# A change to a kernel

A Trainium2 kernel in raw Bass. Each change is traced through the code before it is run; then its result is given, and at the end why.

## The inputs

From the reference program:

~~~python
D_MODEL = 1024
BATCH = 1
SEQ = 256
DEPTH = 2
POOL_WINDOWS = (2, 4, 8, 16)
POOL_GROUPS = len(POOL_WINDOWS)
POOL_GROUP_DIM = D_MODEL // POOL_GROUPS
POOL_WIDTH = POOL_GROUPS * POOL_GROUP_DIM
ATTN_GROUPS = ((128, 1), (512, 4), (2048, 16))
HEADS_PER_GROUP = 4
N_HEADS = HEADS_PER_GROUP * len(ATTN_GROUPS)
HEAD_DIM = D_MODEL // 8
ATTN_WIDTH = N_HEADS * HEAD_DIM
ATTN_OUT = HEADS_PER_GROUP * HEAD_DIM
Q_BLOCK = 64
NEG_INF = -1e30
N_BUCKETS = 32
MAX_DISTANCE = 1024
D_FF = ((8 * D_MODEL // 3 + 255) // 256) * 256
CONV_WIDTH = 3
EPS = 1e-6
SPLITS = [int(s) for s in np.cumsum([POOL_WIDTH, ATTN_WIDTH, ATTN_WIDTH, ATTN_WIDTH, D_MODEL])]
IN_WIDTH = POOL_WIDTH + 3 * ATTN_WIDTH + 2 * D_MODEL
N_EVEN = (DEPTH + 1) // 2
N_ODD = DEPTH // 2
HGRN_DIM = D_MODEL // 2
HGRN_HEAD_DIM = 128
HGRN_HEADS = HGRN_DIM // HGRN_HEAD_DIM
HGRN_CHUNK = 64
S5_DIM = D_MODEL - HGRN_DIM
S5_GROUP = 16
S5_GROUPS = S5_DIM // S5_GROUP
S5_STATE = 64
S5_DT_MIN = 1e-3
def setup_inputs(seed=0):
    out = dict(first_inputs(seed))
    for name, value in second_inputs(seed + 1).items():
        if name != "x":
            out[name + "_2"] = value
    return out
def setup_inputs(seed=0):
    import zlib
    import numpy as np
    out = dict(_drawn_inputs(seed))
    spreads = {}
    factors = {'pool_scale': 2.943,
     'conv_b': 5.437,
     'norm_mix_g_2': 2.71,
     'norm_ffn_g_2': 2.87,
     'final_norm_g_2': 8.29,
     'hgrn_norm_g_2': 6.321,
     's5_a_re_2': 64.0,
     's5_a_im_2': 32.088,
     's5_log_dt_2': 31.768,
     's5_b_re_2': 43.904,
     's5_b_im_2': 45.08,
     's5_c_re_2': 44.056,
     's5_c_im_2': 44.656,
     's5_b_glu_2': 8.0,
     'mla_q_norm_g_2': 8.0,
     'mla_kv_norm_g_2': 8.0,
     'ffn_conv_b_2': 4.167}
    for name, (base, spread) in spreads.items():
        noise = np.random.default_rng([zlib.crc32(name.encode()), seed]).standard_normal(out[name].shape)
        drawn = base * np.exp(spread * noise) if base else spread * noise
        out[name] = __import__('jax').numpy.asarray(drawn.astype(out[name].dtype))
    for name, factor in factors.items():
        out[name] = (out[name] * factor).astype(out[name].dtype)
    return out
~~~

## The kernel

This version passes the check below. Parts that the changes do not touch are left out, as marked.

~~~python
from contextlib import ExitStack
import concourse.bass as bass
from concourse import mybir
import numpy as np
F32 = mybir.dt.float32
F32R = mybir.dt.float32r
I32 = mybir.dt.int32
ACT = mybir.ActivationFunctionType
ALU = mybir.AluOpType
AX = mybir.AxisListType
P = 128
S = 256
ST = S // P
D = 1024
DC = D // P
DH = 128
SLOTS = 4
# ... lines 18 to 28 left out
CLASS = 4
NC = S // CLASS
PADT = 8
# ... lines 32 to 36 left out
BANK = 512
# ... lines 38 to 44 left out
MH = 8
# ... lines 46 to 51 left out
    def __init__(self, kind, n, ncol, kc, tiles, banks, start=True, stop=True, halves=False, fixed=None):
        self.kind, self.n, self.ncol, self.kc, self.tiles, self.banks = kind, n, ncol, kc, tiles, banks
# ... lines 54 to 59 left out
def ttiles(cols, kc, x0=0):
    return [(t * cols, "t", [(c, x0 + c) for c in range(kc)], 0, cols, t) for t in range(ST)]
def make_plan():
    plan = []
    def ffn(n):
        for j in range(PAIRS):
            plan.append(Block("up_a", n, 256, DC, htiles(256, DC), 2, halves=True))
            plan.append(Block("up_g", n, 256, DC, htiles(256, DC), 2, halves=True))
        for j in range(4):
            for k, (c0, kc) in enumerate(((0, 8), (8, 8), (16, 6))):
                plan.append(Block("down", n, 256, kc, htiles(256, kc, c0), 2, k == 0, k == 2, True))
    for layer in range(2):
        for kind in "vqkug":
            if kind == "v":
                for j in range(6):
                    plan.append(Block("v", layer, 512, 4, ttiles(512, 4, 4 * (j % 2)), 2, j % 2 == 0, j % 2 == 1))
                continue
            if kind in "qk":
                plan += [Block(kind, layer, 256, DC, htiles(256, DC), 2, halves=True) for _ in range(6)]
                continue
            plan += [Block(kind, layer, 256, DC, ftiles(256, DC), 1) for _ in range({"u": 4, "g": 6}[kind])]
        pool = [((2 * g + t) * S, "f", [(2 * g + c, 2 * g + c) for c in range(2)], t * P, P, 0)
                for g in range(4) for t in range(2)]
        plan.append(Block("pool", layer, 256, DC, pool, 0))
        plan += [Block("g", layer, 256, DC, ftiles(256, DC), 1) for _ in range(2)]
        plan += [Block("wb", layer, 512, 4, ftiles(512, 4), 2) for _ in range(2)]
        plan += [Block("wa", layer, 256, DC, ftiles(256, DC), 1) for _ in range(4)]
        plan += [Block("wo", layer, 256, DC, ftiles(256, DC), 1) for _ in range(4)]
        ffn(layer)
    for kind in ("eu", "eu", "ef", "ef", "eq", "eq", "ei", "ei", "eg", "eg", "glu"):
        if kind == "glu":
            plan.append(Block("glu", 0, 512, 4, ftiles(512, 4, 4), 2))
        else:
            plan.append(Block(kind, 0, 256, DC, ttiles(256, DC) if kind == "ei" else ftiles(256, DC), 1))
    plan += [Block("eo", 0, 512, 4, ftiles(512, 4, 4 if j < 2 else 0), 2, j < 2, j >= 2, fixed=2 * (j % 2))
             for j in range(4)]
    ffn(2)
    plan += [Block("mp", 0, 256, DC, ftiles(256, DC), 1) for _ in range(3)]
# ... lines 98 to 104 stand in the diff
    for b in plan:
        b.freed = 0
        if b.start and b.banks:
            free = (0, 2, 6) if b.halves else {1: (0, 1, 2), 2: (0, 2), 4: (0,)}[b.banks]
            bank = min(free, key=lambda k: max(last[k:k + b.banks])) if b.fixed is None else b.fixed
            b.freed = max(last[bank:bank + b.banks])
# ... lines 111 to 117 left out
    return plan
PLAN = make_plan()
OFFSETS = [0]
for _b in PLAN:
    OFFSETS.append(OFFSETS[-1] + _b.used)
def last(kind, n=0):
    return max(i for i, b in enumerate(PLAN) if b.kind == kind and b.n == n)
def first(kind, n=0):
    return next(i for i, b in enumerate(PLAN) if b.kind == kind and b.n == n)
def at(kind, j, n=0):
    return [i for i, b in enumerate(PLAN) if b.kind == kind and b.n == n][j]
BETWEEN = {0: ("uq", 2), 1: ("uv", 1), 2: ("uq", 3)}
# ... lines 130 to 139 left out
CONSTS = (("ident", P), ("rotate", P), ("causal", P), ("inv_count", 4 * S), ("freq", 1), ("chunk_causal", CH))
CCOL, NCONST = {}, 0
# ... lines 142 to 144 left out
class Side:
    def __init__(self, eng, own):
        self.eng, self.own, self.given, self.taken, self.last = eng, own, {}, {}, None
    def give(self, ins, sem=None):
        sem = sem or self.own
        ins.then_inc(sem, 1)
        self.given[sem.name] = self.given.get(sem.name, 0) + 1
        self.last = (sem, self.given[sem.name])
        return ins
# ... lines 154 to 156 left out
    def settle(self):
        self.eng.wait_ge(*self.last)
def two_blocks_kernel(nc, a):
    ctx = ExitStack()
    with ctx:
        base = [(nc.sbuf_base + 31) // 32 * 32]
        def region(size):
            at = base[0]
            base[0] += size
            return at
        def tile(name, at, shape, dt=F32):
            return nc.alloc_sbuf_tensor_at(name, shape, dt, offset=at)
        K = 1024
# ... lines 170 to 177 left out
        tmp = tile("tmp", at_tmp, [P, DC, S])
# ... lines 179 to 182 left out
        small = tile("small", region(256), [P, 64])
        rstd = tile("rstd", region(2080), [P, 2 * S + 2])
        gg = tile("gg", region(32), [P, DC])
        cos_r = tile("cos_r", region(K), [P, 1, S])
        sin_r = tile("sin_r", region(K), [P, 1, S])
# ... lines 188 to 212 left out
        xb_hi, xb_lo = xb_two[:, :, 0, :], xb_two[:, :, 1, :]
# ... lines 214 to 234 left out
        c6 = tile("c6", r_hid, [P, 6, S])
        qn = tile("qn", r_hid + 6 * K, [P, MH, S])
        rx = tile("rx", r_hid + 14 * K, [P, 4, S])
        kn = tile("kn", r_hid + 18 * K, [P, MH, S])
        v3 = tile("v3", r_hid + 26 * K, [P, ST, MH * DH])
        qr = tile("qr", r_hid + 34 * K, [P, 4, S])
# ... lines 241 to 258 left out
        tab_dram = nc.dram_tensor("bias_table", (SLOTS, P, CLASS * 2 * NC), F32, kind="Internal").ap()
        ctab_dram = nc.dram_tensor("class_table", (2 * SLOTS, P, 2 * NC), F32, kind="Internal").ap()
# ... lines 261 to 263 left out
        G = ctx.enter_context(nc.psum_tensor("gemm", [P, 4 * BANK], F32))
        A = ctx.enter_context(nc.psum_tensor("aux", [P, 4 * BANK], F32))
        ident = cst[:, CCOL["ident"]:CCOL["ident"] + P]
        rotate = cst[:, CCOL["rotate"]:CCOL["rotate"] + P]
        causal = cst[:, CCOL["causal"]:CCOL["causal"] + P]
        freq = cst[:, CCOL["freq"]:CCOL["freq"] + 1]
        ccausal = cst[:, CCOL["chunk_causal"]:CCOL["chunk_causal"] + CH].bitcast(I32)
        eps = small[:, 0:1]
# ... lines 272 to 278 stand in the diff
            at = (b.bank % 4) * BANK
            return (G if b.bank < 4 else A)[:, at:at + b.banks * BANK]
        def halves_of(p):
            p = p.rearrange("p (c q s) -> p c q s", c=2, q=2)
            return p[:, :, 0, :], p[:, :, 1, :]
        def by_class(x):
            return x.rearrange("p (m c) -> p c m", c=CLASS)
        def by_place(x):
# ... lines 287 to 292 stand in the diff
            return ctx.enter_context(nc.semaphore(name))
        par_in, cst_in = sem("par_in"), sem("cst_in")
        x_in = [sem(f"x_in{j}") for j in range(4)]
        par0_in = sem("par0_in")
        raw_half, hi_half, lo_half = ([sem(f"{n}{j}") for j in range(2)] for n in ("raw_half", "hi_half", "lo_half"))
# ... lines 298 to 304 left out
        read_out = sem("read_out")
# ... lines 306 to 316 left out
        lg_ready, exp_ready, prob_ready = sem("lg_ready"), sem("exp_ready"), sem("prob_ready")
# ... lines 318 to 321 left out
        conv_mid, conv_done, act_ready, act_scaled, y_hi, y_ready = (
            sem("conv_mid"), sem("conv_done"), sem("act_ready"), sem("act_scaled"), sem("y_hi"), sem("y_ready"))
        low_ready, x_scaled, gated_ready = sem("low_ready"), sem("x_scaled"), sem("gated_ready")
# ... lines 325 to 343 left out
        rot_ready, rope_ready = sem("rot_ready"), sem("rope_ready")
# ... lines 345 to 348 left out
        def _(sp):
            def load(dst, src, s):
                sp.dma_start(dst, src).then_inc(s, 16)
# ... lines 352 to 385 left out
            def load_bias(c):
# ... lines 387 to 391 left out
                for k in range(CLASS):
                    at = (k - c) % CLASS * n + NC - (k < c)
                    src = bass.AP(tab_dram.tensor, at, [[CLASS * n - 1, NC], [P * CLASS * n, SLOTS], [1, NC]])
                    load(bm[rows, q, :, k * NC:(k + 1) * NC], src, bm_in)
                for k in range(2):
                    g = (k + c) % 2
                    src = bass.AP(ctab_dram.tensor, g * SLOTS * P * n + NC, [[n - 1, NC], [P * n, SLOTS], [1, NC]])
# ... lines 399 to 427 left out
        def _(pe):
            me = Side(pe, None)
            def gemm(i, hi, lo, chunks_at=(), dst=G, middle=False):
                b = PLAN[i]
                wh = w_hi[i % SPL][:, 0:b.used].rearrange("p (c n) -> p c n", c=b.kc)
                wl = w_lo[i % RAW][:, 0:b.used].rearrange("p (c n) -> p c n", c=b.kc)
                if i < 2:
                    pe.wait_ge(lo_half[i], 1)
                else:
                    pe.wait_ge(w_lo_ready, i + 1)
                if b.freed:
                    pe.wait_ge(read_out, b.freed)
                todo = dict(chunks_at)
                mm = None
                parts = [range(len(b.tiles[0][2]))]
                if 6 in todo and b.kc == DC:
                    parts = [range(0, 6), range(6, 8)]
                if i < 2:
                    parts = [range(0, 2), range(2, 4)]
                for part in parts:
                    if i < 2 and part[0] == 2:
                        pe.wait_ge(w_lo_ready, i + 1)
                    for at, (off, kind, pairs, c0, n, t) in enumerate(b.tiles):
                        o = (b.bank * BANK if b.banks else 0) + off
                        for k in part:
                            wc, xc = pairs[k]
                            if xc in todo:
                                me.take(*todo.pop(xc))
                            fresh = b.start and k == 0 and (off % BANK == 0 or b.stop and len(parts) == 1)
                            end = b.stop and k == len(pairs) - 1
                            if kind == "f":
                                out = dst[:, o:o + S]
                                two = [(wh[:, wc, c0:c0 + P], hi[:, xc, :]), (wh[:, wc, c0:c0 + P], lo[:, xc, :]),
                                       (wl[:, wc, c0:c0 + P], hi[:, xc, :])]
                            else:
                                out = dst[:, o:o + n]
                                tok = slice(t * P, (t + 1) * P)
                                two = [(hi[:, xc, tok], wh[:, wc, c0:c0 + n]), (hi[:, xc, tok], wl[:, wc, c0:c0 + n]),
                                       (lo[:, xc, tok], wh[:, wc, c0:c0 + n])]
                            for m, (lhs, rhs) in enumerate(two):
                                mm = pe.matmul(out, lhs, rhs, start=fresh and m == 0, stop=end and m == 2,
                                               skip_group_check=True)
                        if middle and at == 1:
                            me.give(mm, pair_done)
                me.give(mm, mm_done)
            def gemm_halves(i, both, chunks_at=()):
# ... lines 474 to 477 left out
                if b.freed:
                    pe.wait_ge(read_out, b.freed)
# ... lines 480 to 574 left out
            def mixer(layer):
                i = first("v", layer)
                for j in range(18):
# ... lines 578 to 589 left out
                    if layer == 0 and j in (3, 5):
                        if j == 3:
                            pe.wait_ge(hot_ready, 1)
                            me.take(relb_ready)
                            pe.wait_ge(read_out, PLAN[i + 1].out)
# ... lines 595 to 624 left out
            def s5_within(g):
                if g == 0:
# ... lines 627 to 629 left out
                    pe.matmul(A[:, 0:BANK], ident, s5_d.rearrange("p g d n -> p (g d n)"), start=True, stop=False,
                              skip_group_check=True)
                m = None
                for d in range(T5):
                    o = (4 * g + d) * 32
                    for part in range(2):
                        for q in range(4):
                            m = pe.matmul(A[32 * q:32 * q + 32, o:o + 32], s5_v[:, part, g, T5 - 1 - d, q, :],
                                          s5_bc[:, part, 4 * g + q, :], start=False, stop=part == 1,
                                          skip_group_check=True, tile_position=(0, 32 * q))
# ... lines 640 to 658 left out
            def s5_state_inputs():
                m = None
                for g in range(4):
                    for part in range(2):
                        o = (2 * g + part) * NK
                        for c in range(T5):
                            for q in range(4):
                                rows = slice(32 * q, 32 * q + 32)
                                m = pe.matmul(A[:, q * BANK + o:q * BANK + o + NK], s5_w[rows, part, g, c, :],
                                              up[rows, g, c, :], start=c == 0, stop=c == T5 - 1,
                                              skip_group_check=True, tile_position=(32 * q, 0))
# ... lines 670 to 676 left out
            def s5_from_states(groups):
# ... lines 678 to 681 left out
                for g in groups:
                    for c in range(T5):
                        o = g * S + c * NK
                        for part in range(2):
                            for q in range(4):
                                m = pe.matmul(A[32 * q:32 * q + 32, o + 1:o + NK], s5_cw[:, part, 4 * g + q, c, :],
                                              s5_t[2 * part][:, 4 * g + q, 0:NK - 1], start=False, stop=part == 1,
                                              skip_group_check=True, tile_position=(0, 32 * q))
# ... lines 690 to 705 left out
            def chunk_state(n):
                if n == 0:
                    me.take(ket_ready)
                    pe.wait_ge(read_out, PLAN[first("ei") + 1].out)
# ... lines 710 to 730 left out
            def heads_squared():
                me.take(sq_ready)
                m = None
                for c in range(4):
                    m = pe.matmul(A[32 * c:32 * c + 32, 2 * BANK:2 * BANK + S], ones[:, 0:32], tmp[:, c, :],
                                  start=True, stop=True, skip_group_check=True, tile_position=(0, 32 * c))
                me.give(m, ms_ready)
            def spread_heads():
# ... lines 739 to 741 left out
                for c in range(4):
                    rows = slice(32 * c, 32 * c + 32)
                    m = pe.matmul(A[:, c * BANK:c * BANK + S], smask[rows, 0:P], dd[rows, 0:S],
                                  start=True, stop=True, skip_group_check=True, tile_position=(32 * c, 0))
                me.give(m, heads_spread)
            gemm(i, x_hi, x_lo, BY_PAIR)
# ... lines 748 to 750 left out
            gemm(i + 1, x_hi, x_lo)
            me.take(sums2_ready)
            sums_of_squares(sq2[0], 1, bank=1, ready=ms2_ready)
            for j in range(2, 4):
                gemm(i + j, x_hi, x_lo)
            me.take(up_ready)
            token_columns(G[:, 3 * BANK:3 * BANK + S])
            s5_state_inputs()
            gemm(i + 4, x_hi, x_lo)
            s5_from_inputs()
            for j in range(5, 8):
                gemm(i + j, x_hi, x_lo)
            s5_from_states((0, 1))
            gemm(i + 8, x_hi, x_lo)
            s5_from_states((2, 3))
            chunk_scores()
            gemm(i + 9, x_hi, x_lo)
# ... lines 768 to 770 left out
            gemm(first("glu"), xb_hi, xb_lo, {4: (x_ready, 1)})
# ... lines 772 to 774 left out
            gemm(ie, xb_hi, xb_lo, {4: (x_ready, 1)})
            spread_heads()
            gemm(ie + 1, xb_hi, xb_lo)
            gemm(ie + 2, xb_hi, xb_lo, {0: (x_ready, 1)}, middle=True)
            gemm(ie + 3, xb_hi, xb_lo, middle=True)
            ffn(2)
            def latent_sums(cs, o, tokens=None):
                me.take(sq_ready)
                m = None
                for c in cs:
                    m = pe.matmul(A[:, o:o + S], ones[:, :], sqm[:, c, :], start=c == cs[0], stop=c == cs[-1],
                                  skip_group_check=True)
                for t in range(ST if tokens is not None else 0):
                    for c in cs:
# ... lines 789 to 801 stand in the diff
                    norm()
                if j == 1:
                    latent_sums((0, 1), S, 2 * S)
# ... lines 805 to 817 stand in the diff
                    me.take(scores_read)
                b0 = (hd % 2) * BANK
                m = None
                for q in range(ST):
                    nk = (q + 1) * P
                    o = A[:, b0 + q * P:b0 + q * P + nk]
                    pe.matmul(o, qn[:, hd, q * P:(q + 1) * P], kn[:, hd, 0:nk], start=True, stop=False,
                              skip_group_check=True)
                    m = pe.matmul(o, qr[:, hd // 2, q * P:(q + 1) * P], kr[:, hd % 2, 0:nk], start=False,
                                  stop=True, skip_group_check=True)
                me.give(m, scores_ready)
            heads_before = me.taken.get(pv_read.name, 0)
            def head_read(hd):
                pe.wait_ge(pv_read, heads_before + hd + 1)
            def mo_chunk(c):
                head_read(c)
                for i in (first("mo"), first("mo") + 1):
                    b = PLAN[i]
                    wh = w_hi[i % SPL][:, 0:b.used].rearrange("p (c n) -> p c n", c=DC)
                    wl = w_lo[i % RAW][:, 0:b.used].rearrange("p (c n) -> p c n", c=DC)
                    if c == 0:
                        pe.wait_ge(w_lo_ready, i + 1)
                        pe.wait_ge(read_out, b.freed)
                    for t in range(2):
                        o, n = b.bank * BANK + t * S, slice(t * P, (t + 1) * P)
                        two = ((wh[:, c, n], x_hi[:, c, :]), (wh[:, c, n], x_lo[:, c, :]), (wl[:, c, n], x_hi[:, c, :]))
                        for m, (lhs, rhs) in enumerate(two):
                            mm = pe.matmul(G[:, o:o + S], lhs, rhs, start=c == 0 and t == 0 and m == 0,
                                           stop=c == DC - 1 and m == 2, skip_group_check=True)
                    if c == DC - 1:
                        me.give(mm, mm_done)
            m_scores(0)
            for j in range(MH + 2):
                if j in (1, 5):
                    me.take(rope_ready)
                if j == 2:
# ... lines 854 to 868 stand in the diff
                    if hd:
                        head_read(hd - 1)
                    if hd == 0:
                        me.take(rope_ready)
                    if hd == 4:
                        pe.wait_ge(read_out, PLAN[at("uv", 1)].out)
                    o = 3 * BANK
                    pe.matmul(A[:, o:o + S], v3[:, 0, hd * DH:(hd + 1) * DH], pm[:, 0:S], start=True, stop=False,
                              skip_group_check=True)
                    mm = pe.matmul(A[:, o + P:o + S], v3[:, 1, hd * DH:(hd + 1) * DH], pm[:, S:S + P], start=False,
                                   stop=True, skip_group_check=True)
# ... lines 880 to 888 left out
            for j in range(2, 4):
                gemm(first("mo") + j, x_hi, x_lo)
            ffn(3)
            sums_of_squares(tmp, DC, pairs=4)
        @block.scalar
        def _(act):
            me = Side(act, act_own)
            def split(i):
                if i >= N:
                    return
                n = PLAN[i].used
# ... lines 900 to 902 left out
                me.give(act.activation(w_hi[i % SPL][:, 0:n], raw[i % RAW][:, 0:n], ACT.Copy), w_hi_ready)
            def split_next(i):
                split(i + SPL)
# ... lines 906 to 908 left out
            def hi(dst, src, scale=1.0):
                me.take(x_f32)
                me.give(act.activation(dst, src, ACT.Copy, scale=scale), x_hi_ready)
            def root(outs):
                me.take(ms_ready)
                for k, (dst, off, width, count_) in enumerate(outs):
                    ins = act.activation(dst, A[:, off:off + width], ACT.Sqrt, bias=eps, scale=1.0 / count_)
                me.give(ins, rms_ready)
            def feed(j, g, xh=x_hi, x=h, sq=tmp, classes=False):
                for c in (2 * j, 2 * j + 1):
                    out, src = (by_place(xh[:, c, :]), in_fours(x[:, c, :])) if classes else (xh[:, c, :], x[:, c, :])
                    ins = act.activation(out, src, ACT.Copy, scale=g(c))
# ... lines 921 to 924 left out
            def feed_after(i, g, xh=x_hi, step=1, then=lambda k: None, classes=False, fed=lambda j: None):
                for j in range(4):
# ... lines 927 to 929 left out
                    act.wait_ge(read_out, PLAN[i + step * j + step - 1].out)
# ... lines 931 to 934 left out
            def psum(i):
                act.wait_ge(mm_done, i + 1)
                return out_banks(PLAN[i])
            def ffn(n, then, xh=x_hi):
# ... lines 939 to 947 left out
                for j in range(PAIRS):
# ... lines 949 to 958 left out
                    for t in range(2):
                        ins = act.activation(c[:, t, :], x[:, t, :], ACT.Identity, bias=vec(f"convb.{n}", 2 * j + t),
                                             scale=vec(f"conv{centre}.{n}", 2 * j + t))
# ... lines 962 to 976 left out
            def mixer(layer):
# ... lines 978 to 1010 left out
                for k in range(DC):
                    ins = act.activation(po_h[:, k, :], A[:, k * S:(k + 1) * S], ACT.Copy,
                                         scale=vec(f"pool_scale.{layer}", k))
# ... lines 1014 to 1081 left out
            def second_squares(j):
                if j >= 2:
                    act.wait_ge(pair2_added, j - 1)
                for c in range(2):
                    ins = act.activation(sq2[min(j, 1)][:, c, :], h[:, 2 * j + c, :], ACT.Square,
                                         scale=vec("norm_f", 2 * j + c))
# ... lines 1088 to 1112 left out
            def sigmoid_in(j):
                act.wait_ge(gate_in, 19 + j)
                me.give(act.activation(sgate[:, j * BANK:(j + 1) * BANK], fe[:, j * BANK:(j + 1) * BANK], ACT.Tanh,
                                       scale=0.5), gate_ready)
# ... lines 1117 to 1135 left out
            me.give(act.activation(tmp[:, 4:8, :].rearrange("p g (n c) -> p g n c", c=T5),
                                   A[:, 0:2 * BANK].rearrange("p (g c n) -> p g n c", g=4, c=T5), ACT.Gelu_apprx_tanh))
            me.settle()
            me.give(act.activation(xb_hi[:, 4:8, :], tmp[:, 4:8, :], ACT.Copy), x_hi_ready)
# ... lines 1140 to 1142 left out
            p = psum(ig)
            for k in range(4):
                ins = act.activation(z_second[:, k * S:(k + 1) * S], p[:, k * S:(k + 1) * S], ACT.Tanh, bias=hbglu[:, k:k + 1],
                                     scale=0.5)
            me.give(ins, gate_ready)
            split_next(ig)
            hi(xb_hi[:, 4:8, :], tmp[:, 4:8, :], 0.5)
            me.take(o_ready)
            me.give(act.activation(tmp[:, 0:4, :].rearrange("p c s -> p (c s)"), A[:, 0:2 * BANK], ACT.Square), sq_ready)
            root([(dd[:, 0:S], 2 * BANK, S, DH)])
            for c in range(4):
                ins = act.activation(key[:, c * S:(c + 1) * S], A[:, c * S:(c + 1) * S], ACT.Copy, scale=vec("hgrn_g", c))
# ... lines 1155 to 1157 left out
            hi(xb_hi[:, 0:4, :], tmp[:, 0:4, :])
            split_next(ie + 1)
            def feed_pair(j):
                if j % 2:
                    act.wait_ge(read_out, PLAN[ie + 2 + j // 2].out)
# ... lines 1163 to 1174 left out
            root([(rstd[:, 0:S], 0, S, D)])
            def latents(j, cs, name, c0):
                act.wait_ge(read_out, PLAN[i + j].out)
                for c in cs:
                    ins = act.activation(xb_hi[:, c, :], c6[:, c, :], ACT.Copy, scale=vec(name, c - c0))
                me.give(ins, x_hi_ready)
                k = cs[0] if cs[0] < 2 else cs[0] - 1
                return act.activation(sqm[:, k:k + len(cs), :], c6[:, cs[0]:cs[-1] + 1, :], ACT.Square)
            me.give(latents(0, (0, 1), "kv_g", 0), sq_ready)
            split_next(i + 1)
            latents(1, (3,), "q_g", 3)
            root([(rstd[:, S:2 * S + 2], S, S + 2, 256)])
            me.give(latents(2, (4, 5), "q_g", 3), sq_ready)
# ... lines 1188 to 1195 stand in the diff
                    me.take(rs_ready)
                    act.activation(l[:, 0:P], l[:, 0:P], ACT.Copy, scale=m_rs[k][:, 0:1])
                    me.give(act.activation(l[:, P:3 * P], l[:, P:3 * P], ACT.Copy, scale=m_rs[k][:, 1:2]), prob_ready)
                if j < MH:
                    me.take(lg_ready)
                    l = lm[:, j % 2, :, :].rearrange("p k n -> p (k n)")
                    act.activation(l[:, 0:P], l[:, 0:P], ACT.Exp, bias=m_nm[j % 2][:, 0:1],
# ... lines 1203 to 1208 stand in the diff
                    me.take(pv_ready)
                    me.give(act.activation(x_hi[:, j - 2, :], A[:, 3 * BANK:3 * BANK + S], ACT.Copy), pv_hi)
                if 1 <= j <= MH:
                    me.take(tr_ready)
                    me.give(act.activation(pm[:, :], A[:, 2 * BANK:2 * BANK + 3 * P], ACT.Copy), pt_ready)
            i = first("mo")
            split_next(i)
            for j in range(4):
                act.wait_ge(read_out, PLAN[i + j].out)
                feed(j, named("ffn.1"), xb_hi)
                if j:
                    split_next(i + j)
            def squares(i):
                for j in range(4):
                    split_all(i + 3 * j, 3)
                    act.wait_ge(read_out, PLAN[i + 3 * j + 2].out)
                    me.give(act.activation(tmp[:, 2 * j:2 * j + 2, :], h[:, 2 * j:2 * j + 2, :], ACT.Square), sq_ready)
            ffn(3, squares)
            root([(rstd[:, 0:S], 0, S, D)])
        @block.vector
        def _(v):
            me = Side(v, dve_own)
            def split(i):
                if i >= N:
                    return
                n = PLAN[i].used
# ... lines 1235 to 1238 left out
            def split_next(i):
                split(i + SPL)
            def lo(dst, src, hi_, scale=1.0):
                me.take(x_hi_ready)
                me.give(v.scalar_tensor_tensor(out=dst, in0=src, scalar=scale, in1=hi_.bitcast(F32), op0=ALU.mult,
                                               op1=ALU.subtract), x_ready)
            def psum(i):
                v.wait_ge(mm_done, i + 1)
                return out_banks(PLAN[i])
            def feed(j, g, xh=x_hi, xl=x_lo, x=h, classes=False):
                me.take(x_hi_ready)
                for c in (2 * j, 2 * j + 1):
                    out, src, high = xl[:, c, :], x[:, c, :], xh[:, c, :].bitcast(F32)
                    if classes:
                        out, src, high = by_place(out), in_fours(src), by_place(high)
                    ins = v.scalar_tensor_tensor(out=out, in0=src, scalar=g(c), in1=high, op0=ALU.mult, op1=ALU.subtract)
# ... lines 1255 to 1271 left out
            def by_token(dst, i, chunks=2, r=0):
                scale = rstd[:, r:r + S].rearrange("p (o s) -> p o s", o=1).to_broadcast([P, chunks, S])
# ... lines 1274 to 1290 left out
            def add_halves(out, i, lows):
                first_half, _ = halves_of(psum(i))
                me.take(low_ready)
                me.give(v.tensor_tensor(out, lows, first_half, ALU.add), read_out)
            def ffn(n, g, xh=x_hi, xl=x_lo, then=lambda k: None, classes=False):
# ... lines 1296 to 1298 left out
                for j in range(PAIRS):
# ... lines 1300 to 1304 left out
                    scale = rstd[:, 0:S].rearrange("p (o s) -> p o s", o=1).to_broadcast([P, 2, S])
# ... lines 1306 to 1346 left out
            def class_values(p, g):
                for c in range(CLASS):
                    t, r = divmod(c, 2)
                    src, dst = (slice(k * NC, (k + 1) * NC) for k in (r, r if g == 1 else 1 - r))
# ... lines 1351 to 1353 left out
            def pool_input(j, i):
                scale = rstd[:, 0:S].rearrange("p (o c m) -> p o c m", o=1, c=CLASS).to_broadcast([P, 2, CLASS, NC])
# ... lines 1356 to 1579 left out
            def queries(j):
                by_token(qb[:, j * BANK:(j + 1) * BANK].rearrange("p (c s) -> p c s", c=2), i + 4 + j)
            v24 = v2.rearrange("p (t n) -> p t n", t=ST)
            def values(j):
                p = psum(i + 6 + j)
                for t in range(ST):
                    ins = v.tensor_scalar(v24[:, t, j * S:(j + 1) * S], p[:, t * S:(t + 1) * S], rstd[:, S + t:S + t + 1],
                                          None, ALU.mult)
                me.give(ins, read_out)
# ... lines 1589 to 1699 left out
            me.give(v.tensor_copy(small[:, 46:47], small[:, 0:1]), read_out)
            lo(xb_lo[:, 4:8, :], tmp[:, 4:8, :], xb_hi[:, 4:8, :], 0.5)
# ... lines 1702 to 1712 left out
            me.give(v.tensor_tensor(tmp[:, 0:4, :], key.rearrange("p (c s) -> p c s", c=4),
                                    A.rearrange("p (c n) -> p c n", c=4)[:, :, 0:S], ALU.mult), x_f32)
            lo(xb_lo[:, 0:4, :], tmp[:, 0:4, :], xb_hi[:, 0:4, :])
            split_next(ie + 1)
            me.take(h_ready)
            def add_pair(j):
                b = PLAN[ie + 2 + j // 2]
# ... lines 1720 to 1724 left out
                me.give(v.tensor_tensor(hh, hh, out_banks(b)[:, (j % 2) * BANK:(j % 2 + 1) * BANK], ALU.add),
                        read_out if j % 2 else h_added)
# ... lines 1727 to 1736 left out
            def latents(j, cs, name, c0):
                by_token(c6[:, 2 * j:2 * j + 2, :], i + j)
# ... lines 1739 to 1741 left out
                for c in cs:
                    ins = v.scalar_tensor_tensor(out=xb_lo[:, c, :], in0=c6[:, c, :], scalar=vec(name, c - c0),
                                                 in1=xb_hi[:, c, :].bitcast(F32), op0=ALU.mult, op1=ALU.subtract)
                me.give(ins, x_ready)
            def inverse(a0, a1):
                me.take(rms_ready)
                me.give(v.reciprocal(rstd[:, a0:a1], rstd[:, a0:a1]))
                me.settle()
            def keys(j):
                p = psum(at("uk", j))
# ... lines 1752 to 1761 stand in the diff
                p = psum(at("uq", j))
                v.tensor_tensor(qn[:, 2 * j:2 * j + 2, :],
# ... lines 1764 to 1783 stand in the diff
            inverse(S, 2 * S + 2)
# ... lines 1785 to 1801 stand in the diff
                if j >= 2:
                    me.take(tr_ready)
                me.take(scores_ready)
                l, k = lm[:, j % 2, :, :], j % 2
                ps = A[:, k * BANK:k * BANK + 3 * P].rearrange("p (k n) -> p k n", k=3)
                v.tensor_scalar(l[:, 1, :], ps[:, 1, :], scale, None, ALU.mult)
                me.give(v.scalar_tensor_tensor(out=l[:, 0:3:2, :], in0=ps[:, 0:3:2, :], scalar=scale, in1=cz,
# ... lines 1809 to 1835 stand in the diff
                                            x_hi[:, j - 2, :].bitcast(F32), ALU.subtract), pv_read)
            i = first("mo")
            add_h(i, 0)
            add_h(i + 1, 1)
            split_next(i)
            for j in range(4):
# ... lines 1842 to 1844 left out
                feed(j, named("ffn.1"), xb_hi, xb_lo)
# ... lines 1846 to 1851 left out
            for c in range(DC):
                ins = v.scalar_tensor_tensor(out=tmp[:, c, :], in0=h[:, c, :], scalar=vec("final", c), in1=rstd[:, 0:S],
# ... lines 1854 to 1857 left out
        def _(g):
# ... lines 1859 to 1862 left out
            def sum_squares(between=()):
                me.take(pair_squared)
                for j in range(1, 4):
# ... lines 1866 to 1868 left out
                    tt(tmp[:, 0:2, :], tmp[:, 0:2, :], tmp[:, 2 * j:2 * j + 2, :], ALU.add, sums_ready if j == 3 else None)
# ... lines 1870 to 1958 left out
            def ffn(n, between=()):
                i = first("up_a", n)
                scale = rstd[:, 0:S].rearrange("p (o s) -> p o s", o=1).to_broadcast([P, 2, S])
# ... lines 1962 to 1971 left out
            for layer in range(2):
# ... lines 1973 to 1983 left out
                for j in range(4):
                    g.wait_ge(read_out, PLAN[first("u", layer) + j].out)
                    src, length = ub[:, 2 * j:2 * j + 2, :], S + 2 * PADT
                    for k in range(j + 1):
                        step = 1 << k
                        length -= step
                        dst = pool_w[k % 2]
# ... lines 1991 to 1993 left out
                        src = dst
# ... lines 1995 to 2015 left out
            g.wait_ge(read_out, PLAN[first("down", 1) + 11].out)
# ... lines 2017 to 2046 left out
    rotate = np.zeros((P, P), np.float32)
# ... lines 2048 to 2082 left out
    uq = a["mla_w_uq_2"][0].reshape(384, MH, 192)
# ... lines 2084 to 2093 left out
        elif b.kind in base:
# ... lines 2095 to 2103 left out
        elif b.kind in even:
# ... lines 2105 to 2115 left out
        elif b.kind in ("uk", "uv"):
# ... lines 2117 to 2120 left out
        elif b.kind in ("up_a", "up_g"):
# ... lines 2122 to 2173 left out
~~~

## The check

Each version is built for the chip and then run in the instruction-level simulator with its race detector on. The run must end, and the outputs must be finite and agree with the reference within bounds. A version can fail by a data race, a semaphore race, a deadlock, NaN or inf, wrong values, a read of memory that it has not written, or a refusal by the build. The simulator fills memory that was never written with NaN and refuses most reads of bytes that still belong to an earlier tile. The race detector takes semaphore waits and drains, with what follows from them, as order. Queue order serves between TensorE's matmuls and transposes, except in the row-tile case below; on another engine it does not order a compute instruction's write after an earlier compute instruction's read, whatever the distance. It also counts as data races, when nothing orders them, two engines on one PSUM bank and 32-partition quadrant, reads included; two matmuls from different row tiles of one tiling mode into one bank and quadrant; and two Pool instructions in which different Q7 cores both read or both write the same 16 partitions, the cores being counted from each operand's start partition. A wait on an engine's compute instruction covers its earlier compute instructions. Most reads of SBUF or PSUM bytes last written under another tensor's name are refused, padding included.

## Change 1, to the kernel above

~~~diff
--- before.py
+++ after.py
@@ -98,7 +98,7 @@
     uq = [Block("uq", 0, 384, 3, ftiles(384, 3, 3), 2) for _ in range(4)]
     uk = [Block("uk", 0, 512, 2, ftiles(512, 2), 2) for _ in range(2)]
     uv = [Block("uv", 0, 512, 2, ttiles(512, 2), 2) for _ in range(2)]
-    plan += [uk[0], uv[0], uq[0], uk[1], uq[1], uq[2], uv[1], uq[3]]
+    plan += [uk[0], uv[0], uq[0], uq[1], uk[1], uq[2], uv[1], uq[3]]
     plan += [Block("mo", 0, 256, DC, ftiles(256, DC), 1) for _ in range(4)]
     ffn(3)
     out, last, bank = 0, [0] * 8, 0
@@ -272,7 +272,7 @@
         fbase, fslope, hbglu = small[:, 4:8], small[:, 8:12], small[:, 12:16]
         lbt = small[:, 16:28]
         mx, nm, sums, rs = small[:, 28:29], small[:, 29:30], small[:, 30:31], small[:, 31:32]
-        m_mx, m_nm, m_sums, m_rs = ([small[:, 48 + 4 * n + 2 * k:50 + 4 * n + 2 * k] for k in range(2)] for n in range(4))
+        _, m_nm, m_sums, m_rs = ([small[:, 48 + 4 * n + 2 * k:50 + 4 * n + 2 * k] for k in range(2)] for n in range(4))
         def vec(name, c):
             return par[:, COL[name] + c:COL[name] + c + 1]
         def out_banks(b):
@@ -287,6 +287,8 @@
             return x.rearrange("p (c m) -> p m c", c=CLASS)
         def in_fours(x):
             return x.rearrange("p (m c) -> p m c", c=CLASS)
+        turned_at = [A[:, 2 * BANK + S:3 * BANK], A[:, 3 * BANK + S:4 * BANK], A[:, 3 * BANK + S:4 * BANK],
+                     G[:, 3 * BANK + S:4 * BANK]]
         def inv_count(g):
             return cst[:, CCOL["inv_count"] + g * S:CCOL["inv_count"] + (g + 1) * S]
         def sem(name):
@@ -789,13 +791,11 @@
                         m = pe.matmul(A[:, tokens + t:tokens + t + 1], sqm[:, c, t * P:(t + 1) * P], ones[:, 0:1],
                                       start=c == cs[0], stop=c == cs[-1], skip_group_check=True)
                 me.give(m, ms_ready)
-            TURNED = 3 * BANK + S
-            def turned(src, dst=A):
-                me.give(pe.matmul(dst[:, TURNED:TURNED + S], rotate, src, start=True, stop=True, skip_group_check=True),
-                        rot_ready)
+            def turned(src, place):
+                me.give(pe.matmul(place, rotate, src, start=True, stop=True, skip_group_check=True), rot_ready)
             def turned_q(j):
                 pe.wait_ge(read_out, PLAN[at("uq", j)].out)
-                turned(rx[:, j, :], G if j == 3 else A)
+                turned(rx[:, j, :], turned_at[j])
             for j in range(3):
                 gemm(first("mp") + j, x_hi, x_lo, BY_PAIR if j == 0 else ())
                 if j == 0:
@@ -805,13 +805,14 @@
             gemm(at("uk", 0), xb_hi, xb_lo, {0: (x_ready, 1)})
             latent_sums((2, 3, 4), 2 * BANK)
             pe.wait_ge(read_out, PLAN[first("mp") + 1].out)
-            turned(c6[:, 2, :])
+            turned(c6[:, 2, :], turned_at[1])
             gemm(at("uv", 0), xb_hi, xb_lo)
             gemm(at("uq", 0), xb_hi, xb_lo, {3: (x_ready, 1), 4: (x_ready, 1)})
+            gemm(at("uq", 1), xb_hi, xb_lo)
+            turned_q(0)
             gemm(at("uk", 1), xb_hi, xb_lo)
-            gemm(at("uq", 1), xb_hi, xb_lo)
             me.take(rope_ready)
-            turned_q(0)
+            turned_q(1)
             me.take(rope_ready)
             def m_scores(hd):
                 if hd >= 2:
@@ -854,15 +855,12 @@
                     turned_q(2)
                 if j + 1 < MH:
                     m_scores(j + 1)
-                if j == 0:
-                    turned_q(1)
                 if j in BETWEEN:
                     gemm(at(*BETWEEN[j]), xb_hi, xb_lo)
+                if j == 4:
+                    turned_q(3)
                 for c in SHARES.get(j, ()):
                     mo_chunk(c)
-                if j == 4:
-                    head_read(1)
-                    turned_q(3)
                 if j >= 2:
                     hd = j - 2
                     me.take(pt_ready)
@@ -1188,8 +1186,15 @@
             split_next(i + 2)
             split_next(at("uk", 0))
             root([(rstd[:, 0:S], 2 * BANK, S, 384)])
-            for k in (at("uv", 0), at("uq", 0), at("uk", 1), at("uq", 1)):
+            for k in (at("uv", 0), at("uq", 0), at("uq", 1), at("uk", 1)):
                 split_next(k)
+            def second_values():
+                p = psum(at("uv", 1))
+                act.wait_ge(read_out, PLAN[at("uq", 2)].out)
+                for t in range(ST):
+                    ins = act.activation(v3[:, t, 512:1024], p[:, t * BANK:(t + 1) * BANK], ACT.Copy,
+                                         scale=rstd[:, 2 * S + t:2 * S + t + 1])
+                ins.then_inc(read_out, 1)
             for j in range(MH + 2):
                 if 1 <= j <= MH:
                     l, k = lm[:, (j - 1) % 2, :, :].rearrange("p k n -> p (k n)"), (j - 1) % 2
@@ -1203,6 +1208,8 @@
                                    accum_out=m_sums[j % 2][:, 0:1])
                     me.give(act.activation(l[:, P:3 * P], l[:, P:3 * P], ACT.Exp, bias=m_nm[j % 2][:, 1:2],
                                            accum_out=m_sums[j % 2][:, 1:2]), exp_ready)
+                if j == 2:
+                    second_values()
                 if j - 1 in BETWEEN:
                     split_next(at(*BETWEEN[j - 1]))
                 if j >= 2:
@@ -1752,10 +1759,10 @@
                 me.give(v.tensor_tensor(kn[:, 4 * j:4 * j + 4, :],
                                         rstd[:, S:2 * S].rearrange("p (o s) -> p o s", o=1).to_broadcast([P, 4, S]),
                                         p.rearrange("p (c s) -> p c s", c=4), ALU.mult), read_out)
-            def values(j):
-                p = psum(at("uv", j))
+            def first_values():
+                p = psum(at("uv", 0))
                 for t in range(ST):
-                    ins = v.tensor_scalar(v3[:, t, j * 512:(j + 1) * 512], p[:, t * BANK:(t + 1) * BANK],
+                    ins = v.tensor_scalar(v3[:, t, 0:512], p[:, t * BANK:(t + 1) * BANK],
                                           rstd[:, 2 * S + t:2 * S + t + 1], None, ALU.mult)
                 me.give(ins, read_out)
             def queries(j):
@@ -1764,20 +1771,19 @@
                                 rstd[:, 0:S].rearrange("p (o s) -> p o s", o=1).to_broadcast([P, 2, S]),
                                 p[:, 0:2 * S].rearrange("p (c s) -> p c s", c=2), ALU.mult)
                 me.give(v.tensor_tensor(rx[:, j, :], rstd[:, 0:S], p[:, 2 * S:3 * S], ALU.mult), read_out)
-            TURNED = 3 * BANK + S
-            def rope(turned, src, keep, at=A):
+            def rope(turned, src, keep, place):
                 me.settle()
                 me.give(v.tensor_tensor(keep, src, cos_r[:, 0, :], ALU.mult))
                 me.take(rot_ready)
-                me.give(v.tensor_tensor(turned, sin_r[:, 0, :], at[:, TURNED:TURNED + S], ALU.mult))
+                me.give(v.tensor_tensor(turned, sin_r[:, 0, :], place, ALU.mult))
                 me.settle()
             def rope_k():
-                rope(tmp[:, 5, :], c6[:, 2, :], tmp[:, 4, :])
+                rope(tmp[:, 5, :], c6[:, 2, :], tmp[:, 4, :], turned_at[1])
                 me.take(kr_zero)
                 v.tensor_tensor(kr[0:64, 0, :], tmp[0:64, 5, :], tmp[0:64, 4, :], ALU.add)
                 me.give(v.tensor_tensor(kr[64:P, 1, :], tmp[64:P, 5, :], tmp[64:P, 4, :], ALU.add), rope_ready)
             def rope_q(j):
-                rope(qr[:, j, :], rx[:, j, :], tmp[:, j, :], G if j == 3 else A)
+                rope(qr[:, j, :], rx[:, j, :], tmp[:, j, :], turned_at[j])
                 me.give(v.tensor_tensor(qr[:, j, :], qr[:, j, :], tmp[:, j, :], ALU.add), rope_ready)
             latents(0, (0, 1), "kv_g", 0)
             latents(1, (3,), "q_g", 3)
@@ -1785,17 +1791,15 @@
             latents(2, (4, 5), "q_g", 3)
             keys(0)
             split_next(at("uk", 0))
-            values(0)
+            first_values()
             inverse(0, S)
             queries(0)
             split_next(at("uv", 0))
             rope_k()
+            queries(1)
             rope_q(0)
             split_next(at("uq", 0))
             keys(1)
-            queries(1)
-            split_next(at("uk", 1))
-            split_next(at("uq", 1))
             scale = 192 ** -0.5
             cz = causal.rearrange("p (o n) -> p o n", o=1).to_broadcast([P, 2, P])
             def m_soft_a(j):
@@ -1809,27 +1813,34 @@
                                                op0=ALU.mult, op1=ALU.add), scores_read)
                 me.settle()
                 lf = l.rearrange("p k n -> p (k n)")
-                v.tensor_reduce(m_mx[k][:, 0:1], lf[:, 0:P], AX.X, ALU.max)
-                me.give(v.tensor_reduce(m_mx[k][:, 1:2], lf[:, P:3 * P], AX.X, ALU.max))
-                me.settle()
-                me.give(v.tensor_scalar(m_nm[k], m_mx[k], -1.0, None, ALU.mult), lg_ready)
+                v.tensor_reduce(m_nm[k][:, 0:1], lf[:, 0:P], AX.X, ALU.max, negate=True)
+                me.give(v.tensor_reduce(m_nm[k][:, 1:2], lf[:, P:3 * P], AX.X, ALU.max, negate=True), lg_ready)
             def m_soft_b(j):
                 k = j % 2
                 me.take(exp_ready)
                 me.give(v.reciprocal(m_rs[k], m_sums[k]), rs_ready)
-            filled = {"uq": queries, "uv": values}
             for j in range(MH + 2):
                 if 1 <= j <= MH:
                     m_soft_b(j - 1)
+                if j == 1:
+                    split_next(at("uq", 1))
                 if j < MH:
                     m_soft_a(j)
+                if j == 1:
+                    queries(2)
+                if j == 2:
+                    split_next(at("uk", 1))
+                if j == 3:
+                    v.wait_ge(read_out, PLAN[at("uv", 1)].out)
+                    me.given[read_out.name] = PLAN[at("uv", 1)].out
+                    queries(3)
                 if j in (0, 2, 4):
                     rope_q(1 + j // 2)
-                if j - 1 in BETWEEN:
-                    kind, k = BETWEEN[j - 1]
-                    filled[kind](k)
-                if j in (2, 3, 6):
-                    split_next(at(*BETWEEN[min(j - 2, 2)]))
+                if j == 2:
+                    split_next(at("uq", 2))
+                    split_next(at("uv", 1))
+                if j == 6:
+                    split_next(at("uq", 3))
                 if j >= 2:
                     me.take(pv_hi)
                     me.give(v.tensor_tensor(x_lo[:, j - 2, :], A[:, 3 * BANK:3 * BANK + S],
~~~

### Trace

1. Hunks in order.
 - Plan: uk1 and uq1 swap; all are 2-bank blocks.
 - `m_mx` is dropped; `small` columns 48:52 go unused.
 - `turned_at` gives one place per rotation: A bank 2 upper half, A bank 3 upper half twice, G bank 3 upper half.
 - PE: `turned` takes a place; uq1 precedes uk1; `turned_q(0)` moves before uk1, and `turned_q(1)` before the loop; `turned_q(3)` precedes `mo_chunk` and loses `head_read(1)`.
 - ACT: split order follows the plan; `second_values` reads uv1 from PSUM and increments `read_out`.
 - DVE: `first_values` only; `rope` takes a place; `queries(1)` moves before `rope_q(0)`; the reduces negate; splits and `queries` get fixed loop trips; `me.given` is rewritten.

2. Plan and counts. With m the first mp block: uk0 m+3, uv0 m+4, uq0 m+5, uq1 m+6, uk1 m+7, uq2 m+8, uv1 m+9, uq3 m+10, mo m+11. The PE issues uk0, uv0, uq0, uq1, uk1, then by `BETWEEN` uq2 (j=0), uv1 (j=1), uq3 (j=2). `mm_done` therefore rises in plan order. Two-bank blocks choose from (0, 2), so positions alternate as before the swap. The block two positions back frees each: uq2 waits for uq1, uv1 for uk1, uq3 for uq2.

3. Does `read_out` still rise in plan order? DVE gives uk0, uv0, uq0, uq1 (`queries(1)`), uk1 (`keys(1)`), then uq2 at j=1. ACT runs `act.wait_ge(read_out, PLAN[at("uq", 2)].out)`, then `ins.then_inc(read_out, 1)` for uv1. DVE at j=3 runs `v.wait_ge(read_out, PLAN[at("uv", 1)].out)` before `queries(3)`. DVE's j=2 trip gives no `read_out`. Increments from two engines are strictly chained, so no wait can be met by the wrong one. `me.given[...] = PLAN[at("uv", 1)].out` brings the local count level, so the next give gets uq3.out.

4. A bank 2. `latent_sums((2, 3, 4), 2 * BANK)` writes it and ACT's `root` reads it. Could `turned_q(0)` write there during the root? It waits for uq0.out; `queries(0)` follows `inverse(0, S)`, which takes `rms_ready`. That closes it. DVE then reads columns 256:512 in `rope_q(0)`. Loop transposes later use columns 0:384 of that bank (ACT copies `A[:, 2 * BANK:2 * BANK + 3 * P]`). The second `me.take(rope_ready)` precedes `m_scores(0)`, so that reader has finished.

5. A bank 3. The key rotation goes to `turned_at[1]`, read by `rope_k`. `turned_q(1)` writes the same place after the first `me.take(rope_ready)`. `rope_q(1)` reads it at DVE j=0. PE takes that signal at j=1, before `turned_q(2)` at j=2. The `rope_q(2)` signal is taken at hd 0, before the head product writes bank 3. The fifth take, at j=5, is for `rope_q(3)`. Five gives and five takes. `rot_ready` follows k, q0, q1, q2, q3 on both sides.

6. G bank 3 and the lost `head_read(1)`. `turned_q(3)` waits for uq3.out, which on the chain in step 3 follows the reads of uv1 and uq2 as well. mo blocks have one bank from (0, 1, 2), so `mo_chunk` may run beside DVE's read of G bank 3 without sharing a bank. Its `start=True` clears bits over only the written bank and quadrants, as the Trainium skill's PSUM page states; no open group lies there.

7. Who writes query and key bytes before each score? `m_scores(0)` needs qn 0:2, qr 0, kr and the first four kn heads: ahead of `rope_q(0)`. At j=1, `m_scores(2)` needs `queries(1)`, also ahead. At j=3, `m_scores(4)` needs `keys(1)`, before `rope_q(1)`, and `queries(2)`, before `rope_q(2)`; both signals are taken by j=2. At j=5, `m_scores(6)` follows `rope_q(3)`, itself after `queries(3)`. All are covered.

8. `second_values` on ACT. Its PSUM input is guarded by `mm_done`; its scale `rstd[:, 2S+t]` was inverted by DVE long before uq2.out. An ACT Copy with a per-partition scale appears in `feed` too. PE's hd 4 waits for uv1.out before reading `v3` columns 512:1024. mo blocks reusing uv1's banks wait on `b.freed`. No unguarded reader remains.

9. Softmax. `v.tensor_reduce(m_nm[k][:, 0:1], ..., negate=True)` stores minus the maximum where `tensor_scalar` by -1 stored it. ACT takes `lg_ready` on the second reduce, which covers the first. `m_nm[k]` is rewritten at j+2, after `m_soft_b(j+1)` took `exp_ready` for j+1 and hence j. The Trainium skill does not say how the builder spells `negate`; a refusal remains a small risk.

10. Can the deferred DVE splits starve the PE? SPL and the split bodies are left out. uv1 is needed at PE j=1. With SPL 3 its low half comes from `split_next(at("uq", 1))` at DVE j=1, after `m_soft_b(0)`, which needs only scores 0. uq3 comes from `split_next(uk1)` at j=2, after `m_soft_a(2)`; that takes the first `tr_ready`. ACT takes the head j-1 transpose in trip j, so the transpose falls within PE j=1, before uq3's gemm. mo0 and mo1 come at j=2, from uq2 and uv1. No cycle.
 With SPL 2, uv1 would need `split_next(uk1)` at j=2, behind `tr_ready`, which would follow the uv1 gemm: a cycle. The old code put uq2's and uv1's splits at j=2 and 3 and left uq3's until j=6. That fits SPL 3, where the first two feed mo0 and mo1 and the last feeds mo2, unused until after the loop. The printed lines lean to no deadlock without proving it.

11. `second_values` as a cycle: ACT j=2 waits for the uv1 gemm (PE j=1) and `queries(2)` (DVE j=1); neither needs anything from ACT after trip 2's exponentials. DVE j=3 waits on ACT j=2. `turned_q(3)` at PE j=4 waits on DVE j=3, whose `m_soft_a(3)` needs scores 3 and the head-1 transposes from PE j=2. It advances.

12. Forecast: a pass is expected. The riskiest new access is ACT's read of uv1 with its `read_out` increment, closed by the wait on uq2.out and DVE's wait on uv1.out. The residual risk is a deadlock through the unseen SPL, then a refusal over `negate`.

Verdict before the run: it passes the check (chance of passing: 81 in 100).

### Result

The version passed the check. It also gave the right result on a Trainium2 chip.

## Why change 1 passed

A near version failed with a data race:

~~~text
RaceCondition: Single-core race (core 0)
READ(low_92) without proper synchronization with prior op WRITE(low_92) which is DVE instruction #1043, but this READ is only synchronized with DVE instructions through #1041.
Prior Instruction I-14942 : DVE TensorTensor wait:S[low_ready]>=92 out=[dt.float32@low_92_set+512:[[1024, 128], [1, 512]]] in=[dt.float32@low_92_set+512:[[1024, 128], [1, 512]], dt.float32@gemm_set:[[2048, 128], [512, 2], [1, 256]]] op=AluOpType.add  update:S[read_out]++1
[cut]
~~~

From that version to this one:

~~~diff
--- before.py
+++ after.py
@@ -1195,5 +1195,5 @@
                     ins = act.activation(v3[:, t, 512:1024], p[:, t * BANK:(t + 1) * BANK], ACT.Copy,
                                          scale=rstd[:, 2 * S + t:2 * S + t + 1])
-                me.give(ins, read_out)
+                ins.then_inc(read_out, 1)
             for j in range(MH + 2):
                 if 1 <= j <= MH:
@@ -1833,4 +1833,5 @@
                 if j == 3:
                     v.wait_ge(read_out, PLAN[at("uv", 1)].out)
+                    me.given[read_out.name] = PLAN[at("uv", 1)].out
                     queries(3)
                 if j in (0, 2, 4):
~~~

The place that could most easily break is the DVE's own count of `read_out`. `give` records `self.given.get(sem.name, 0) + 1` and sets `self.last`; `settle` then waits with `self.eng.wait_ge(*self.last)`. The `Side` object counts only what its own engine gives. Moving the second value block to ACT adds one `read_out` increment that the DVE never counts.

The DVE waits for that increment with `v.wait_ge(read_out, PLAN[at("uv", 1)].out)`, and `me.given[read_out.name] = PLAN[at("uv", 1)].out` raises its count to match, so `queries(3)` and every later give record the true value.

The near version has the wait but not the assignment. Its other differing line, `me.give(ins, read_out)` on ACT, raises the semaphore just the same and only records the increment in ACT's own `Side`, so it does not help the DVE's count. Each later recorded value is one too low, so a settle after a `read_out` give can pass on the previous increment. The message fits: I-14942 is the add of the shape in `add_halves`, updating `read_out`, and the read of `low_92` is ordered only through DVE instruction #1041, not #1043. The reader is not printed; likely it is a DVE instruction after `settle`.

The rule comes from the code's `Side`. The Trainium skill's VectorE page agrees that a same-engine read after write needs more than queue order. The near version was not run on a chip, as far as is shown.

The trace in hindsight. The forecast was right. Step 3 decided it: the waits chain the two engines' increments, and `me.given[...]` brings the local count level. It did not say that `settle` depends on that count, which the printed `give` and `settle` show and the near run's message fits. 

Step 10 rested on left-out lines: `SPL`, the split bodies and the transposes' place. The pass settles that no deadlock arises and that `negate=True` builds, the doubt in step 9. It does not print `SPL`. Step 2's bank alternation also leaned on lines left out of the plan's bank bookkeeping.

To carry over. When one engine's increment of a shared semaphore moves to another engine, check every locally kept count of that semaphore, since a later self-wait computed from it can pass one increment early even where the explicit waits are right.
